# A change to a kernel

A Trainium2 kernel in Tile for eight cores. Each change is traced through the code before it is run; then its result is given, and at the end why.

## The inputs

From the reference program:

~~~python
D_MODEL = 1024
BATCH = 1
SEQ = 256
DEPTH = 2
GRID_W = 64
N_MEM = 256
HEAD_DIM = 64
NORM_EPS = 1e-6
MEM_HEADS = 4
MEM_DIM = MEM_HEADS * HEAD_DIM
MIX_DIM = D_MODEL - MEM_DIM
NA_HEADS = MIX_DIM // HEAD_DIM
NA_WIN_H = 8
NA_WIN_W = 16
NA_QBLK_W = 16
NA_KBLK_W = NA_QBLK_W + NA_WIN_W
NA_IN = 3 * MIX_DIM + MEM_DIM
GLA_HEADS = 4
GLA_DK = MIX_DIM // 2 // GLA_HEADS
GLA_DV = MIX_DIM // GLA_HEADS
GLA_GATE_RANK = 16
GLA_TAU = 16.0
GLA_CHUNK = 64
GLA_IN = 2 * GLA_HEADS * GLA_DK + 2 * MIX_DIM + 2 * GLA_GATE_RANK + MEM_DIM
N_GROUPS = 4
EXPERTS_PER_GROUP = 8
N_EXPERTS = N_GROUPS * EXPERTS_PER_GROUP
TOP_K = 2
EXPERT_FF = 512
MOE_BLOCK = 256
N_NA_LAYERS = (DEPTH + 1) // 2
N_GLA_LAYERS = DEPTH // 2
kernel_name = "hybrid_na_gla_hmoe_encoder"
_drawn_inputs = setup_float32
def setup_float32(seed: int = 0) -> dict:
    key = jax.random.key(0)
    ks = jax.random.split(key, 21)
    nrm = lambda k, shape, s: jax.random.normal(k, shape, jnp.float32) * s
    D = D_MODEL
    return {
        "x": nrm(ks[0], (BATCH, SEQ, D), 1.0),
        "mem": nrm(ks[1], (BATCH, N_MEM, D), 1.0),
        "mem_norm": 1.0 + nrm(ks[2], (D,), 0.02),
        "final_norm": 1.0 + nrm(ks[3], (D,), 0.02),
        "norm_mix": 1.0 + nrm(ks[4], (DEPTH, D), 0.02),
        "norm_ffn": 1.0 + nrm(ks[5], (DEPTH, D), 0.02),
        "w_mem_kv": nrm(ks[6], (DEPTH, D, 2 * MEM_DIM), D ** -0.5),
        "w_out": nrm(ks[7], (DEPTH, D, D), D ** -0.5),
        "na_w_in": nrm(ks[8], (N_NA_LAYERS, D, NA_IN), D ** -0.5),
        "na_rpb": nrm(ks[9], (N_NA_LAYERS, NA_HEADS, 2 * NA_WIN_H - 1, 2 * NA_WIN_W - 1), 0.1),
        "gla_w_in": nrm(ks[10], (N_GLA_LAYERS, D, GLA_IN), D ** -0.5),
        "gla_gate_up": nrm(ks[11], (N_GLA_LAYERS, 2, GLA_GATE_RANK, GLA_HEADS * GLA_DK), GLA_GATE_RANK ** -0.5),
        "gla_gate_bias": nrm(ks[12], (N_GLA_LAYERS, 2, GLA_HEADS * GLA_DK), 0.1),
        "gla_out_norm": 1.0 + nrm(ks[13], (N_GLA_LAYERS, GLA_DV), 0.02),
        "moe_w_group": nrm(ks[14], (DEPTH, D, N_GROUPS), D ** -0.5),
        "moe_b_group": nrm(ks[15], (DEPTH, N_GROUPS), 0.01),
        "moe_w_router": nrm(ks[16], (DEPTH, D, N_EXPERTS), D ** -0.5),
        "moe_b_router": nrm(ks[17], (DEPTH, N_EXPERTS), 0.01),
        "moe_w1": nrm(ks[18], (DEPTH, N_EXPERTS, D, EXPERT_FF), D ** -0.5),
        "moe_w3": nrm(ks[19], (DEPTH, N_EXPERTS, D, EXPERT_FF), D ** -0.5),
        "moe_w2": nrm(ks[20], (DEPTH, N_EXPERTS, EXPERT_FF, D), EXPERT_FF ** -0.5),
    }
def setup_float32(seed=0):
    import zlib
    import numpy as np
    out = dict(_drawn_inputs(seed))
    spreads = {}
    factors = {'mem_norm': 8.0,
     'final_norm': 27.043,
     'moe_b_group': 29.672,
     'na_rpb': 4.206,
     'gla_gate_up': 4.6,
     'gla_gate_bias': 8.0,
     'gla_out_norm': 31.44,
     'moe_b_router': 8.0,
     'norm_ffn': 2.672}
    for name, (base, spread) in spreads.items():
        noise = np.random.default_rng([zlib.crc32(name.encode()), seed]).standard_normal(out[name].shape)
        drawn = base * np.exp(spread * noise) if base else spread * noise
        out[name] = __import__('jax').numpy.asarray(drawn.astype(out[name].dtype))
    for name, factor in factors.items():
        out[name] = (out[name] * factor).astype(out[name].dtype)
    return out
def setup_inputs():
    return {k: jnp.asarray(v).astype(jnp.bfloat16) for k, v in setup_float32(0).items()}
~~~

## The kernel

This version passes the check below. Parts that the changes do not touch are left out, as marked.

~~~python
import numpy as np
from concourse import mybir
import concourse.bass as bass
A8 = ("core_a", "core_b", "hbm")
BF, F32, F16 = mybir.dt.bfloat16, mybir.dt.float32, mybir.dt.float16
AF = mybir.ActivationFunctionType
OP = mybir.AluOpType
X = mybir.AxisListType.X
G8 = [list(range(8))]
EPS = 1e-6
NEG = -30000.0
def input_shard_spec():
    return {
        "moe_w1": (None, A8, None, None),
        "moe_w3": (None, A8, None, None),
        "moe_w2": (None, A8, None, None),
        "w_out": (None, None, A8),
        "moe_w_group": (None, A8, None),
        "moe_w_router": (None, A8, None),
    }
def _consts():
    i = np.arange(128)
    ident = np.eye(128, dtype=np.float32)
    J = np.zeros((128, 128), np.float32)
# ... lines 25 to 30 left out
    maskrev = np.concatenate([m[::-1], m[::-1]], 0)
    maskrev = np.tile(maskrev, (1, 4))
    U = (i[:, None] < i[None, :]).astype(np.float32)
    ones = np.ones((128, 128), np.float32)
    iota = np.tile(np.arange(64, dtype=np.float32)[None, :] - 64.0, (128, 1))
    MU = np.ones((128, 2, 256), np.float32)
    ML = np.zeros((128, 2, 64), np.float32)
# ... lines 38 to 46 left out
    return a.astype(ml_dtypes.bfloat16), b.astype(ml_dtypes.bfloat16)
def kernel(tc, ins, outs):
    with tc.manual_schedule():
        _program(tc, ins, outs)
def _program(tc, ins, outs):
    nc = tc.nc
    V, S, P, T, SY = nc.vector, nc.scalar, nc.gpsimd, nc.tensor, nc.sync
    ET = mybir.EngineType
    SYNC = mybir.DependencyInfo(mybir.DependencyClass.Sync, mybir.DependencyReason.DATA)
# ... lines 56 to 58 left out
    with (
        tc.tile_pool(name="sb", bufs=1) as sb,
        tc.tile_pool(name="wt", bufs=4) as wt,
        tc.tile_pool(name="ps", bufs=8, space=bass.MemoryType.PSUM) as pp,
    ):
        def t(shape, dt, name, tag=None):
            return sb.tile(shape, dt, name=name, tag=tag or name)
        def ps(shape, dt, name):
            return pp.tile(shape, dt, name=name, tag="ps")
        x = t([128, 2, 1024], BF, "x")
        mem = t([128, 2, 1024], BF, "mem")
        src = t([128, 2, 1024], BF, "src", "sl")
        CA = t([128, 640], BF, "CA")
        CB = t([128, 960], BF, "CB")
        grow = t([40, 128], BF, "grow")
# ... lines 74 to 76 left out
        S.preload_act_table_set("natural_log_exp_and_others")
        S.dma_start(out=CA[:], in_=dca[:, :])
        SY.dma_start(out=x[:, 1], in_=xv[:, 1])
        S.dma_start(out=grow[0:16, :], in_=ins["norm_mix"][:].rearrange("l (k p) -> (l k) p", p=128))
        S.dma_start(out=grow[16:32, :], in_=ins["norm_ffn"][:].rearrange("l (k p) -> (l k) p", p=128))
        S.dma_start(out=grow[32:40, :], in_=ins["mem_norm"][:].rearrange("(k p) -> k p", p=128))
        pid = SY.partition_id()
        pidv = V.partition_id()
        pidp = P.partition_id()
        wq = t([128, 8, 128], BF, "wq")
        wkk = t([128, 8, 128], BF, "wkk")
        wv = t([128, 8, 128], BF, "wv")
# ... lines 89 to 103 left out
        rb = t([128, 2, 2, 160], BF, "rb")
# ... lines 105 to 116 left out
        P.dma_start(out=wrt[:, :, 0:4], in_=ins["moe_w_group"][:].rearrange("l p f -> p l f"))
        P.dma_start(out=wrt[:, :, 4:36], in_=ins["moe_w_router"][:].rearrange("l p f -> p l f"))
        rbias = t([128, 2, 36], BF, "rbias")
        P.dma_start(out=rbias[:, :, 0:4], in_=ins["moe_b_group"][:].unsqueeze(0).to_broadcast([128, 2, 4]))
        P.dma_start(out=rbias[:, :, 4:36], in_=ins["moe_b_router"][:].unsqueeze(0).to_broadcast([128, 2, 32]))
        ident = CA[:, 0:128]
        maskrev = CA[:, 384:640]
# ... lines 124 to 126 left out
        MU = CB[:, 320:832].rearrange("p (j i) -> p j i", j=2)
        ML = CB[:, 832:960].rearrange("p (j i) -> p j i", j=2)
        W1, W3, W2 = {}, {}, {}
        flight = []
        DEPTH = 4
        def wload(dst, src):
            d = SY.dma_start(out=dst, in_=src)
            if len(flight) >= DEPTH:
                tc.add_manual_dep(d.ins, flight[-DEPTH].name, SYNC, reason="bounded weight loads in flight")
            flight.append(d.ins)
        def load_pair(l, pr):
            es = (2 * pr, 2 * pr + 1)
            for nm, D in (("w1", W1), ("w3", W3)):
                for e in es:
                    D[l, e] = wt.tile([128, 8, 512], BF, name=nm)
# ... lines 142 to 144 left out
            for e in es:
                W2[l, e] = wt.tile([128, 4, 1024], BF, name="w2")
# ... lines 147 to 172 left out
        gub = t([32, 2, 96], BF, "gub")
        gu = t([32, 2, 96], F32, "gu")
        P.memset(gub[:], 0.0)
        P.dma_start(out=gub[0:16, 0, :], in_=ins["gla_gate_up"][0, 0, :, bass.ds(hdp * 96, 96)])
        P.dma_start(out=gub[16:32, 1, :], in_=ins["gla_gate_up"][0, 1, :, bass.ds(hdp * 96, 96)])
        gbb = t([1, 2, 96], BF, "gbb")
        P.dma_start(out=gbb[:], in_=ins["gla_gate_bias"][:, :, bass.ds(hdp * 96, 96)])
        onb = t([128, 96], BF, "onb")
        P.dma_start(out=onb[:], in_=ins["gla_out_norm"][:, bass.ds((pidp % 2) * 96, 96)].to_broadcast([128, 96]))
        fnb = t([128, 128], BF, "fnb")
        P.dma_start(out=fnb[:], in_=ins["final_norm"][bass.ds(pidp * 128, 128)].unsqueeze(0).to_broadcast([128, 128]))
        epst = t([128, 1], F32, "epst")
        V.memset(epst[:], EPS)
        onesf = t([128, 128], F32, "onesf")
        V.memset(onesf[:], 1.0)
        onesr = t([1, 256], BF, "onesr")
        V.memset(onesr[:], 1.0)
        identf = t([128, 128], F32, "identf")
        V.tensor_copy(identf[:], ident)
        gT_ps = ps([128, 40], BF, "gT_ps")
        T.transpose(gT_ps[:], grow[:], ident[0:40, 0:40])
        gT = t([128, 40], F32, "gT")
        V.tensor_copy(gT[:], gT_ps[:])
        gmix0, gffn, gmem = gT[:, 0:8], (gT[:, 16:24], gT[:, 24:32]), gT[:, 32:40]
        gsrc = t([128, 8], F32, "gsrc")
        hi6v = (pidv + 2) // 8
        V.tensor_copy(gsrc[:], gT[:, bass.ds(hi6v * 32, 8)])
        junk = t([128, 1024], F32, "junk")
        junkv = t([128, 1024], BF, "junkv", "Tbig0")
        junk2 = t([128, 256], F32, "junk2")
        ssq = t([128, 6], F32, "ssq")
        rs4 = t([128, 6], F32, "rs4")
        S.activation(junk[:], x[:, 0], AF.Square, accum_out=ssq[:, 0:1])
        def psq(a, i, j):
            V.scalar_tensor_tensor(junkv[:], a[:, i], 1.0, a[:, i], OP.mult, OP.mult, accum_out=ssq[:, j:j + 1])
        xh = t([128, 8, 256], F16, "xh")
        xl = t([128, 8, 256], F16, "xl")
        sh = t([128, 8, 256], F16, "sh")
        sl = t([128, 8, 256], F16, "Tyrecv")
        def rsqrt(dst, src, n):
            S.activation(dst, src, AF.Ln, bias=epst[:], scale=1.0 / n)
            S.activation(dst, dst, AF.Exp, scale=-0.5)
        def hilo(k2, a, g, hi, lo):
            xp = ps([128, 2, 256], F32, "xp")
            for kk in range(2):
                k = 2 * k2 + kk
                for i in range(2):
                    T.matmul(xp[:, kk, 128 * i:128 * i + 128], a[:, i, 128 * k:128 * k + 128], ident, start=True, stop=True)
            for kk in range(2):
                k = 2 * k2 + kk
                S.activation(hi[:, k], xp[:, kk], AF.Copy, scale=g[:, k:k + 1])
            for kk in range(2):
                k = 2 * k2 + kk
                V.scalar_tensor_tensor(lo[:, k], xp[:, kk], g[:, k:k + 1], hi[:, k], OP.mult, OP.subtract)
        for k2 in range(4):
            hilo(k2, x, gmix0, xh, xl)
        S.activation(junk[:], x[:, 1], AF.Square, accum_out=ssq[:, 1:2])
        for k2 in range(4):
            hilo(k2, src, gsrc, sh, sl)
        S.activation(junk[:], src[:, 0], AF.Square, accum_out=ssq[:, 2:3])
# ... lines 233 to 235 left out
        rss = rs4[:, 2:4]
# ... lines 237 to 242 left out
        for k in range(8):
            T.matmul(k_ps[:], wkk[:, k], sh[:, k], start=(k == 0), stop=False)
            T.matmul(k_ps[:], wkk[:, k], sl[:, k], start=False, stop=(k == 7))
        def bcrow(cols, name):
            p = ps([128, 256], F32, name + "_ps")
            for i in range(2):
                T.matmul(p[:, 128 * i:128 * i + 128], cols[:, i:i + 1].to_broadcast([128, 128]), identf[:], start=True, stop=True)
            return p
        Js = t([128, 128], BF, "Js")
        V.tensor_copy(Js[:], CA[:, bass.ds(hi6v * 128 + 128, 128)])
        bias = t([128, 2, 2, 256], BF, "bias", "bias")
        for h in range(2):
            for qt in range(2):
                r0 = rb[:, h, qt, 0:157]
                win = bass.AP(r0.tensor, r0.offset, [list(r0.ap[0]), [31, 4], [1, 64]])
                V.tensor_tensor(bias[:, h, qt].rearrange("p (a b) -> p a b", a=4), win,
                                maskrev.rearrange("p (a b) -> p a b", a=4), OP.add)
        bcs_ps = bcrow(rss, "bcs")
        bcx_ps = bcrow(rsx, "bcx")
        qT = t([128, 256], F32, "qT")
        kT = t([128, 256], F32, "kT")
# ... lines 264 to 266 left out
        v0 = t([128, 2, 128], F16, "v0")
# ... lines 268 to 271 left out
        ident16 = t([128, 128], F16, "ident16")
# ... lines 273 to 276 left out
            for qt in range(2):
                T.matmul(s_ps[h][:, qt], qT[hh, 128 * qt:128 * qt + 128], kT[hh, :], start=True, stop=False)
                T.matmul(s_ps[h][:, qt], Js[:], bias[:, h, qt], start=False, stop=True)
        v_ps = ps([128, 2, 128], F32, "v_ps")
        for i in range(2):
            for k in range(8):
                T.matmul(v_ps[:, i], sh[:, k, 128 * i:128 * i + 128], wv[:, k], start=(k == 0), stop=False)
                T.matmul(v_ps[:, i], sl[:, k, 128 * i:128 * i + 128], wv[:, k], start=False, stop=(k == 7))
        nm = [t([128, 2], F32, f"nm{h}") for h in range(2)]
        sm = [t([128, 2], F32, f"sm{h}") for h in range(2)]
        pr_ = [t([128, 2, 256], F32, f"pr{h}") for h in range(2)]
# ... lines 288 to 291 left out
        for h in range(2):
            for qt in range(2):
                S.activation(pr_[h][:, qt], s_ps[h][:, qt], AF.Exp, bias=nm[h][:, qt:qt + 1], accum_out=sm[h][:, qt:qt + 1])
            S.activation(v0[:, h], v_ps[:, h], AF.Copy, scale=rss[:, h:h + 1])
        def norm_transpose(h):
            V.reciprocal(sm[h][:], sm[h][:])
            for qt in range(2):
                V.tensor_scalar(p16[h][:, qt], pr_[h][:, qt], sm[h][:, qt:qt + 1], None, OP.mult)
            tp = [ps([128, 256], F16, "tp") for kt in range(2)]
            for kt in range(2):
                for qt in range(2):
                    T.transpose(tp[kt][:, 128 * qt:128 * qt + 128], p16[h][:, qt, 128 * kt:128 * kt + 128], ident16[:])
            S.copy(pt[h][:, 0], tp[0][:])
            V.tensor_copy(pt[h][:, 1], tp[1][:])
        o_ps = ps([128, 256], F32, "o_ps")
        def pv(h):
            hh = slice(64 * h, 64 * h + 64)
            for kt in range(2):
                T.matmul(o_ps[hh, :], v0[:, kt, hh], pt[h][:, kt], start=(kt == 0), stop=(kt == 1))
        norm_transpose(0)
        pv(0)
        norm_transpose(1)
        pv(1)
        att0 = t([128, 256], F16, "att0")
        V.tensor_copy(att0[:], o_ps[:])
        def allgather(dst, src, pat="R p f -> S p R f"):
            with tc.collective(replica_groups=G8, shared_outs=[dst[:]], sems=1) as cc:
                inc = cc.remote_dma_broadcast_einops(dst[:], src[:], remote_sem=cc.sems[0], repeat=pat)
                cc.wait_inc(cc.sems[0], inc, acquire=[dst[:]])
        def alltoall(dst, src):
            with tc.collective(replica_groups=G8, shared_outs=[dst[:]], sems=1) as cc:
                inc = cc.remote_dma_broadcast_einops(dst[:], src[:], remote_sem=cc.sems[0], rearrange="R p S f -> S p R f")
                cc.wait_inc(cc.sems[0], inc, acquire=[dst[:]])
        att_all = t([128, 8, 256], F16, "att_all0", "sl")
        allgather(att_all, att0)
        xs = t([128, 2, 128], BF, "xs")
        V.tensor_copy(xs[:], x[:, :, bass.ds(pidv * 128, 128)])
        gslf = t([128, 4], F32, "gslf")
# ... lines 330 to 335 left out
        mT = t([128, 8, 256], F16, "mT", "xh")
        def mixer_tail(l, att_all, wo, res, resT):
            pT = ps([128, 256], F32, "pT")
            if l == 0:
                for i in range(2):
                    T.matmul(pT[:, 128 * i:128 * i + 128], xs[:, i], ident, start=(i == 0), stop=False, skip_group_check=True)
            for c in range(8):
                T.matmul(pT[:], wo[:, c], att_all[:, c], start=(l == 1 and c == 0), stop=(c == 7), skip_group_check=True)
            x1T = t([128, 256], F32, f"x1T{l}", "x1T0")
            sq = t([128, 256], F32, f"sq{l}", "Tsq")
            if l == 0:
                S.copy(x1T[:], pT[:])
                S.activation(sq[:], pT[:], AF.Square)
            else:
                V.tensor_tensor(x1T[:], pT[:], resT[:], OP.add)
                S.activation(sq[:], x1T[:], AF.Square)
            pN = ps([128, 2, 128], F32, "pN")
            for i in range(2):
                if l == 0:
                    T.matmul(pN[:, i], ident, xs[:, i], start=True, stop=False)
                for c in range(8):
                    T.matmul(pN[:, i], att_all[:, c, 128 * i:128 * i + 128], wo[:, c], start=(l == 1 and c == 0), stop=(c == 7))
                if i == 0:
                    lp = ps([128, 2, 37], F32, "lp")
                    for j in range(2):
                        T.matmul(lp[:, j, 0:36], x1T[:, 128 * j:128 * j + 128], gwr[:, l], start=True, stop=True)
                    for j in range(2):
                        T.matmul(lp[:, j, 36:37], sq[:, 128 * j:128 * j + 128], onesf[:, 0:1], start=True, stop=True)
                    pay = t([128, 2, 37], F32, f"pay{l}", "Tpay")
                    V.tensor_copy(pay[:], lp[:])
            x1 = t([128, 2, 128], F32, f"x1_{l}")
            x1h = t([128, 2, 128], F16, f"x1h{l}", "Tx1h")
            if l == 0:
                S.copy(x1h[:], pN[:])
                V.tensor_copy(x1[:], pN[:])
            else:
                V.tensor_tensor(x1[:], pN[:], res[:], OP.add)
                S.copy(x1h[:], x1[:])
            pall = t([128, 8, 74], F32, f"pall{l}", "Tpall")
            xall = t([128, 8, 256], F16, f"xall{l}", "sh")
            with tc.collective(replica_groups=G8, shared_outs=[pall[:], xall[:]], sems=2) as cc:
                i0 = cc.remote_dma_broadcast_einops(pall[:], pay[:].rearrange("p a b -> p (a b)"), remote_sem=cc.sems[0], repeat="R p f -> S p R f")
                i1 = cc.remote_dma_broadcast_einops(xall[:], x1h[:].rearrange("p a b -> p (a b)"), remote_sem=cc.sems[1], repeat="R p f -> S p R f")
                cc.wait_inc(cc.sems[0], i0, acquire=[pall[:]])
                cc.wait_inc(cc.sems[1], i1, acquire=[xall[:]])
            return x1, x1T, pall, xall
        def route(l, pall):
            lg = t([128, 2, 37], F32, f"lg{l}", "Tlg")
            V.tensor_reduce(lg[:].rearrange("p a b -> p (a b)"), pall[:].rearrange("p r c -> p c r"), X, OP.add)
            rst = t([128, 2], F32, f"rst{l}", "Trst")
            rsqrt(rst[:], lg[:, :, 36], 1024)
            L = t([128, 2, 36], F32, f"L{l}", "TL")
            for i in range(2):
                V.scalar_tensor_tensor(L[:, i], lg[:, i, 0:36], rst[:, i:i + 1], rbias[:, l], OP.mult, OP.add)
            gl, el = L[:, :, 0:4], L[:, :, 4:36]
# ... lines 391 to 437 left out
        def experts(l, Sx, rg, cm, pf, xall):
# ... lines 439 to 448 left out
                        S.activation(xg[:, k], gp[:, kk], AF.Copy, scale=gffn[l][:, k:k + 1])
                    else:
                        V.tensor_scalar(xg[:, k], gp[:, kk], gffn[l][:, k:k + 1], None, OP.mult)
            svp = ps([128, 2, 5], F32, "svp")
            for pr in range(2):
                for i in range(2):
                    T.matmul(svp[:, pr], Sx[:, i, 128 * pr:128 * pr + 128], rg[:, i], start=(i == 0), stop=(i == 1))
            wp = ps([128, 2, 256], F16, "wp")
            for pr in range(2):
                for i in range(2):
                    T.transpose(wp[:, pr, 128 * i:128 * i + 128], Sx[:, i, 128 * pr:128 * pr + 128], ident16[:])
            sv = t([128, 2, 2], F32, f"sv{l}", "Tsv")
            V.tensor_copy(sv[:, :, 0], svp[:, :, 0])
            for pr in range(2):
                for j in range(2):
                    V.tensor_copy(sv[64 * j:64 * j + 64, pr, 1:2], svp[64 * j:64 * j + 64, pr, 1 + 2 * pr + j:2 + 2 * pr + j])
            wg = t([128, 2, 256], F16, f"wg{l}", "Twg")
            V.tensor_copy(wg[:], wp[:])
            over = nc.values_load(cm[0:1, 0:1], engines=[ET.PE, ET.Activation, ET.DVE, ET.SP], min_val=0, max_val=256,
                                  skip_runtime_bounds_check_because="a count of the 256 tokens")
            ysb = t([128, 2, 1024], F16, f"ysb{l}", "junk")
            cps = {}
            a1 = t([128, 512], F32, f"a1{l}", "Ta1")
            a2 = t([128, 512], F16, f"a2{l}", "Ta2")
            aT = t([128, 4, 128], F16, f"aT{l}", "TaT")
            for pr in range(2):
                es = (2 * pr, 2 * pr + 1)
                h1 = ps([128, 512], F32, "h1")
                h3 = ps([128, 512], F32, "h3")
                for dst, W in ((h1, W1), (h3, W3)):
                    for k in range(8):
                        for j, e in enumerate(es):
                            T.matmul(dst[64 * j:64 * j + 64, :], xg[:, k, 64 * e:64 * e + 64], W[l, e][:, k], start=(k == 0), stop=(k == 7))
                rsl, gsl_ = sv[:, pr, 0:1], sv[:, pr, 1:2]
                S.activation(a1[:], h1[:], AF.Silu, scale=rsl)
                for hh in range(2):
                    ap_ = ps([128, 2, 128], F16, "ap_")
                    c0 = slice(256 * hh, 256 * hh + 256)
                    V.scalar_tensor_tensor(a2[:, c0], h3[:, c0], rsl, a1[:, c0], OP.mult, OP.mult)
                    for f in (2 * hh, 2 * hh + 1):
                        T.transpose(ap_[:, f % 2], a2[:, 128 * f:128 * f + 128], ident16[:])
                    S.copy(aT[:, 2 * hh:2 * hh + 2], ap_[:])
                yys = [ps([128, 512], F32, "yy") for n in range(2)]
                for n in range(2):
                    yy = yys[n]
                    for f in range(4):
                        for j, e in enumerate(es):
                            T.matmul(yy[64 * j:64 * j + 64, :], aT[:, f, 64 * j:64 * j + 64], W2[l, e][:, f, 512 * n:512 * n + 512], start=(f == 0), stop=(f == 3))
                for n in range(2):
                    yy = yys[n]
                    if n == 0:
                        V.tensor_scalar(ysb[:, pr, 0:512], yy[:], gsl_, None, OP.mult)
                    else:
                        S.activation(ysb[:, pr, 512:1024], yy[:], AF.Copy, scale=gsl_)
                    for i in range(2):
                        if pr == 0:
                            cps[i, n] = ps([128, 512], F32, "cp")
                        T.matmul(cps[i, n][:], wg[:, pr, 128 * i:128 * i + 128], ysb[:, pr, 512 * n:512 * n + 512], start=(pr == 0), stop=(pr == 1))
            ysend = t([128, 8, 256], F16, f"ysend{l}", "x")
            for n in range(2):
                for i in range(2):
                    dst = ysend[:, 4 * n:4 * n + 4, 128 * i:128 * i + 128]
# ... lines 511 to 518 left out
            with tc.If(over > 64):
                for b in (64, 192):
                    for e in range(4):
# ... lines 522 to 530 left out
                        svp = ps([128, 5], F32, "svp")
# ... lines 532 to 534 left out
                        h1 = ps([128, 512], F32, "h1")
                        h3 = ps([128, 512], F32, "h3")
                        for dst, nm_ in ((h1, "moe_w1"), (h3, "moe_w3")):
                            for hh in range(2):
                                SY.dma_start(out=fw[:], in_=ins[nm_][l, e, 512 * hh:512 * hh + 512].rearrange("(k p) f -> p k f", p=128))
                                for k in range(4):
                                    T.matmul(dst[:], xg[:, 4 * hh + k, 0:128], fw[:, k], start=(hh == 0 and k == 0), stop=(hh == 1 and k == 3))
                        S.activation(a1[:], h1[:], AF.Silu, scale=svx[:, 0:1])
                        V.scalar_tensor_tensor(a2[:], h3[:], svx[:, 0:1], a1[:], OP.mult, OP.mult)
                        ap_ = ps([128, 4, 128], F16, "ap_")
                        for f in range(4):
                            T.transpose(ap_[:, f], a2[:, 128 * f:128 * f + 128], ident16[:])
                        V.tensor_copy(aT[:], ap_[:])
                        wp = ps([128, 256], F16, "wp")
# ... lines 549 to 553 left out
                            yy = ps([128, 512], F32, "yy")
# ... lines 555 to 564 left out
            alltoall(yrecv, ysend)
            return yrecv
        x1, x1T, pall, xall = mixer_tail(0, att_all, wo0, None, None)
        for i in range(2):
            S.activation(junk[:], mem[:, i], AF.Square, accum_out=ssq[:, 4 + i:5 + i])
        mT = t([128, 8, 256], F16, "mT", "xh")
        for k2 in range(4):
            xp = ps([128, 2, 256], F32, "xp")
# ... lines 573 to 575 left out
                    T.matmul(xp[:, kk, 128 * i:128 * i + 128], mem[:, i, 128 * k:128 * k + 128], ident, start=True, stop=True)
            for kk in range(2):
                k = 2 * k2 + kk
                V.tensor_scalar(mT[:, k], xp[:, kk], gmem[:, k:k + 1], None, OP.mult)
        rt = route(0, pall)
        yrecv = experts(0, *rt, xall)
        rsqrt(rsm, ssq[:, 4:6], 1024)
        bcm_ps = bcrow(rsm, "bcm")
        S.copy(bcm[0:64], bcm_ps[0:64])
        mk_ps = ps([128, 256], F32, "mk_ps")
        for k in range(8):
# ... lines 587 to 593 left out
        mv = t([128, 2, 32], F16, "mv")
        for i in range(2):
            V.tensor_scalar(mv[:, i], mv_ps[:, i], rsm[:, i:i + 1], None, OP.mult)
        V.tensor_copy(gu[:], gub[:])
        x2T = t([128, 256], F32, "x2T", "qT")
        yT = ps([128, 256], F32, "yT")
        for i in range(2):
            for r in range(8):
                T.matmul(yT[:, 128 * i:128 * i + 128], yrecv[:, r, 128 * i:128 * i + 128], ident16[:], start=(r == 0), stop=(r == 7))
        V.tensor_tensor(x2T[:], yT[:], x1T[:], OP.add)
        pay2 = t([128, 130], F32, "pay2", "Tpay")
        sq2 = t([128, 256], F32, "sq2", "Tsq")
        S.activation(sq2[:], x2T[:], AF.Square)
        V.tensor_scalar(pay2[:].bitcast(F16)[:, 0:256], x2T[:], gslf[:, 2:3], None, OP.mult)
        s2 = ps([128, 2], F32, "s2")
        for i in range(2):
            T.matmul(s2[:, i:i + 1], sq2[:, 128 * i:128 * i + 128], onesf[:, 0:1], start=True, stop=True)
        V.tensor_copy(pay2[:, 128:130], s2[:])
        hall = t([128, 8, 130], F32, "hall", "sh")
        allgather(hall, pay2)
        yn = ps([128, 2, 128], F32, "yn")
        for r in range(8):
            T.matmul(yn[:].rearrange("p a b -> p (a b)"), ident16[:], yrecv[:, r], start=(r == 0), stop=(r == 7))
        x2 = t([128, 2, 128], F32, "x2", "kT")
        V.tensor_tensor(x2[:], yn[:], x1[:], OP.add)
        hT = [hall[:].bitcast(F16)[:, k, 0:256] for k in range(8)]
        s1 = t([128, 2], F32, "s1")
        V.tensor_reduce(s1[:], hall[:][:, :, 128:130].rearrange("p r i -> p i r"), X, OP.add)
# ... lines 622 to 630 left out
        V.tensor_tensor(rtok[:], r_ps[:], rs1[:].unsqueeze(2).to_broadcast([128, 2, 32]), OP.mult)
        def projT(cols, m, name):
            p = ps([128, 256], F32, name)
            for k in range(8):
                T.matmul(p[0:m], wl[:, k, cols:cols + m], hT[k], start=(k == 0), stop=(k == 7))
            return p
# ... lines 637 to 662 left out
        for qt in range(2):
# ... lines 664 to 672 left out
        C = t([96, 514], F32, "C")
        V.memset(C[:, 257:258], 0.0)
        V.tensor_copy(k1[:], gk_ps[0:96])
        def cview(off, dims):
            a = C[:]
            return bass.AP(a.tensor, a.offset + off, [list(a.ap[0])] + [list(z) for z in dims])
        def c4(ap):
            return ap.rearrange("p (a b) -> p a b", b=64)
        nref = t([96, 2, 3], F32, "nref")
        D = t([96, 2, 256], F32, "D", "Tbig2")
        DK = t([96, 2, 192], F32, "DK", "Tbig3")
        EQ = t([96, 2, 256], F32, "EQ", "junk")
        EK = t([96, 2, 256], F32, "EK", "xl")
# ... lines 686 to 701 left out
        def stv(d, J):
            w = sq_[d, J].stop - sq_[d, J].start
            return st[:, d, so_[d, J]:so_[d, J] + w]
        def half(ch):
            return slice(64 * (ch % 2), 64 * (ch % 2) + 64)
# ... lines 707 to 741 left out
        AT = t([128, 2, 256], F16, "AT")
# ... lines 743 to 747 left out
        for qt in range(2):
# ... lines 749 to 763 left out
        for qt in range(2):
# ... lines 765 to 785 left out
        att_all = t([128, 8, 256], F16, "att_all1", "sl")
        allgather(att_all, att1)
        x3, x3T, pall, xall = mixer_tail(1, att_all, wo1, x2, x2T)
        rt = route(1, pall)
        yrecv = experts(1, *rt, xall)
        yn = ps([128, 2, 128], F32, "yn")
        for r in range(8):
            T.matmul(yn[:].rearrange("p a b -> p (a b)"), ident16[:], yrecv[:, r], start=(r == 0), stop=(r == 7))
        x4 = t([128, 2, 128], F32, "x4", "kT")
        V.tensor_tensor(x4[:], yn[:], x3[:], OP.add)
        pay4 = t([128, 130], F32, "pay4", "Tpay")
        for i in range(2):
            S.activation(junk2[:, 128 * i:128 * i + 128], x4[:, i], AF.Square, accum_out=pay4[:][:, 128 + i:129 + i])
        V.tensor_tensor(pay4[:].bitcast(F16)[:, 0:256].rearrange("p (a b) -> p a b", a=2), x4[:],
                        fnb[:].unsqueeze(1).to_broadcast([128, 2, 128]), OP.mult)
        fall = t([128, 8, 130], F32, "fall", "sh")
        allgather(fall, pay4)
# ... lines 803 to 810 left out
        S.dma_start(out=outs[0][0, 128:256, :], in_=ob[:, 1])
~~~

## The check

Each version is built for the chip and then run in the instruction-level simulator with its race detector on. The run must end, and the outputs must be finite and agree with the reference within bounds. A version can fail by a data race, a semaphore race, a deadlock, NaN or inf, wrong values, a read of memory that it has not written, or a refusal by the build. The simulator fills memory that was never written with NaN and refuses most reads of bytes that still belong to an earlier tile. Tile gives a tile its slot at its first write; tiles of one tag take their slots in the order in which the code first writes them, while other ready work may be reordered; a deadlock over slots is found when the kernel is built.

## Change 1, to the kernel above

~~~diff
--- before.py
+++ after.py
@@ -65,6 +65,12 @@
             return sb.tile(shape, dt, name=name, tag=tag or name)
         def ps(shape, dt, name):
             return pp.tile(shape, dt, name=name, tag="ps")
+        wz = t([128, 512], BF, "wz")
+        V.memset(wz[:], 0.0)
+        def warm(n):
+            w = ps([128, 512], F32, "w")
+            for _ in range(n):
+                T.matmul(w[:], wz[:, 0:128], wz[:], start=True, stop=True)
         x = t([128, 2, 1024], BF, "x")
         mem = t([128, 2, 1024], BF, "mem")
         src = t([128, 2, 1024], BF, "src", "sl")
@@ -77,9 +83,9 @@
         S.preload_act_table_set("natural_log_exp_and_others")
         S.dma_start(out=CA[:], in_=dca[:, :])
         SY.dma_start(out=x[:, 1], in_=xv[:, 1])
-        S.dma_start(out=grow[0:16, :], in_=ins["norm_mix"][:].rearrange("l (k p) -> (l k) p", p=128))
-        S.dma_start(out=grow[16:32, :], in_=ins["norm_ffn"][:].rearrange("l (k p) -> (l k) p", p=128))
-        S.dma_start(out=grow[32:40, :], in_=ins["mem_norm"][:].rearrange("(k p) -> k p", p=128))
+        P.dma_start(out=grow[0:16, :], in_=ins["norm_mix"][:].rearrange("l (k p) -> (l k) p", p=128))
+        P.dma_start(out=grow[16:32, :], in_=ins["norm_ffn"][:].rearrange("l (k p) -> (l k) p", p=128))
+        P.dma_start(out=grow[32:40, :], in_=ins["mem_norm"][:].rearrange("(k p) -> k p", p=128))
         pid = SY.partition_id()
         pidv = V.partition_id()
         pidp = P.partition_id()
@@ -189,6 +195,7 @@
         V.memset(onesr[:], 1.0)
         identf = t([128, 128], F32, "identf")
         V.tensor_copy(identf[:], ident)
+        warm(7)
         gT_ps = ps([128, 40], BF, "gT_ps")
         T.transpose(gT_ps[:], grow[:], ident[0:40, 0:40])
         gT = t([128, 40], F32, "gT")
@@ -226,6 +233,16 @@
                 V.scalar_tensor_tensor(lo[:, k], xp[:, kk], g[:, k:k + 1], hi[:, k], OP.mult, OP.subtract)
         for k2 in range(4):
             hilo(k2, x, gmix0, xh, xl)
+            if k2 == 2:
+                Js = t([128, 128], BF, "Js")
+                V.tensor_copy(Js[:], CA[:, bass.ds(hi6v * 128 + 128, 128)])
+                bias = t([128, 2, 2, 256], BF, "bias", "bias")
+                for h in range(2):
+                    for qt in range(2):
+                        r0 = rb[:, h, qt, 0:157]
+                        win = bass.AP(r0.tensor, r0.offset, [list(r0.ap[0]), [31, 4], [1, 64]])
+                        V.tensor_tensor(bias[:, h, qt].rearrange("p (a b) -> p a b", a=4), win,
+                                        maskrev.rearrange("p (a b) -> p a b", a=4), OP.add)
         S.activation(junk[:], x[:, 1], AF.Square, accum_out=ssq[:, 1:2])
         for k2 in range(4):
             hilo(k2, src, gsrc, sh, sl)
@@ -243,20 +260,17 @@
         for k in range(8):
             T.matmul(k_ps[:], wkk[:, k], sh[:, k], start=(k == 0), stop=False)
             T.matmul(k_ps[:], wkk[:, k], sl[:, k], start=False, stop=(k == 7))
+        v_ps = [ps([128, 128], F32, "v_ps") for i in range(2)]
+        def v_proj(i):
+            for k in range(8):
+                T.matmul(v_ps[i][:], sh[:, k, 128 * i:128 * i + 128], wv[:, k], start=(k == 0), stop=False)
+                T.matmul(v_ps[i][:], sl[:, k, 128 * i:128 * i + 128], wv[:, k], start=False, stop=(k == 7))
+        v_proj(0)
         def bcrow(cols, name):
             p = ps([128, 256], F32, name + "_ps")
             for i in range(2):
                 T.matmul(p[:, 128 * i:128 * i + 128], cols[:, i:i + 1].to_broadcast([128, 128]), identf[:], start=True, stop=True)
             return p
-        Js = t([128, 128], BF, "Js")
-        V.tensor_copy(Js[:], CA[:, bass.ds(hi6v * 128 + 128, 128)])
-        bias = t([128, 2, 2, 256], BF, "bias", "bias")
-        for h in range(2):
-            for qt in range(2):
-                r0 = rb[:, h, qt, 0:157]
-                win = bass.AP(r0.tensor, r0.offset, [list(r0.ap[0]), [31, 4], [1, 64]])
-                V.tensor_tensor(bias[:, h, qt].rearrange("p (a b) -> p a b", a=4), win,
-                                maskrev.rearrange("p (a b) -> p a b", a=4), OP.add)
         bcs_ps = bcrow(rss, "bcs")
         bcx_ps = bcrow(rsx, "bcx")
         qT = t([128, 256], F32, "qT")
@@ -277,11 +291,7 @@
             for qt in range(2):
                 T.matmul(s_ps[h][:, qt], qT[hh, 128 * qt:128 * qt + 128], kT[hh, :], start=True, stop=False)
                 T.matmul(s_ps[h][:, qt], Js[:], bias[:, h, qt], start=False, stop=True)
-        v_ps = ps([128, 2, 128], F32, "v_ps")
-        for i in range(2):
-            for k in range(8):
-                T.matmul(v_ps[:, i], sh[:, k, 128 * i:128 * i + 128], wv[:, k], start=(k == 0), stop=False)
-                T.matmul(v_ps[:, i], sl[:, k, 128 * i:128 * i + 128], wv[:, k], start=False, stop=(k == 7))
+        v_proj(1)
         nm = [t([128, 2], F32, f"nm{h}") for h in range(2)]
         sm = [t([128, 2], F32, f"sm{h}") for h in range(2)]
         pr_ = [t([128, 2, 256], F32, f"pr{h}") for h in range(2)]
@@ -292,7 +302,7 @@
         for h in range(2):
             for qt in range(2):
                 S.activation(pr_[h][:, qt], s_ps[h][:, qt], AF.Exp, bias=nm[h][:, qt:qt + 1], accum_out=sm[h][:, qt:qt + 1])
-            S.activation(v0[:, h], v_ps[:, h], AF.Copy, scale=rss[:, h:h + 1])
+            S.activation(v0[:, h], v_ps[h][:], AF.Copy, scale=rss[:, h:h + 1])
         def norm_transpose(h):
             V.reciprocal(sm[h][:], sm[h][:])
             for qt in range(2):
@@ -313,7 +323,7 @@
         norm_transpose(1)
         pv(1)
         att0 = t([128, 256], F16, "att0")
-        V.tensor_copy(att0[:], o_ps[:])
+        S.copy(att0[:], o_ps[:])
         def allgather(dst, src, pat="R p f -> S p R f"):
             with tc.collective(replica_groups=G8, shared_outs=[dst[:]], sems=1) as cc:
                 inc = cc.remote_dma_broadcast_einops(dst[:], src[:], remote_sem=cc.sems[0], repeat=pat)
@@ -336,25 +346,24 @@
         mT = t([128, 8, 256], F16, "mT", "xh")
         def mixer_tail(l, att_all, wo, res, resT):
             pT = ps([128, 256], F32, "pT")
+            pN = ps([128, 2, 128], F32, "pN")
             if l == 0:
                 for i in range(2):
                     T.matmul(pT[:, 128 * i:128 * i + 128], xs[:, i], ident, start=(i == 0), stop=False, skip_group_check=True)
+                T.matmul(pN[:].rearrange("p a b -> p (a b)"), ident, xs[:].rearrange("p a b -> p (a b)"), start=True, stop=False, skip_group_check=True)
+            else:
+                T.matmul(pT[:], identf[:], resT[:], start=True, stop=False, skip_group_check=True)
+                T.matmul(pN[:].rearrange("p a b -> p (a b)"), identf[:], res[:].rearrange("p a b -> p (a b)"), start=True, stop=False, skip_group_check=True)
+            warm(6)
             for c in range(8):
-                T.matmul(pT[:], wo[:, c], att_all[:, c], start=(l == 1 and c == 0), stop=(c == 7), skip_group_check=True)
+                T.matmul(pT[:], wo[:, c], att_all[:, c], start=False, stop=(c == 7), skip_group_check=True)
             x1T = t([128, 256], F32, f"x1T{l}", "x1T0")
             sq = t([128, 256], F32, f"sq{l}", "Tsq")
-            if l == 0:
-                S.copy(x1T[:], pT[:])
-                S.activation(sq[:], pT[:], AF.Square)
-            else:
-                V.tensor_tensor(x1T[:], pT[:], resT[:], OP.add)
-                S.activation(sq[:], x1T[:], AF.Square)
-            pN = ps([128, 2, 128], F32, "pN")
+            S.copy(x1T[:], pT[:])
+            S.activation(sq[:], pT[:], AF.Square)
             for i in range(2):
-                if l == 0:
-                    T.matmul(pN[:, i], ident, xs[:, i], start=True, stop=False)
                 for c in range(8):
-                    T.matmul(pN[:, i], att_all[:, c, 128 * i:128 * i + 128], wo[:, c], start=(l == 1 and c == 0), stop=(c == 7))
+                    T.matmul(pN[:, i], att_all[:, c, 128 * i:128 * i + 128], wo[:, c], start=False, stop=(c == 7), skip_group_check=True)
                 if i == 0:
                     lp = ps([128, 2, 37], F32, "lp")
                     for j in range(2):
@@ -365,12 +374,8 @@
                     V.tensor_copy(pay[:], lp[:])
             x1 = t([128, 2, 128], F32, f"x1_{l}")
             x1h = t([128, 2, 128], F16, f"x1h{l}", "Tx1h")
-            if l == 0:
-                S.copy(x1h[:], pN[:])
-                V.tensor_copy(x1[:], pN[:])
-            else:
-                V.tensor_tensor(x1[:], pN[:], res[:], OP.add)
-                S.copy(x1h[:], x1[:])
+            S.copy(x1h[:], pN[:])
+            V.tensor_copy(x1[:], pN[:])
             pall = t([128, 8, 74], F32, f"pall{l}", "Tpall")
             xall = t([128, 8, 256], F16, f"xall{l}", "sh")
             with tc.collective(replica_groups=G8, shared_outs=[pall[:], xall[:]], sems=2) as cc:
@@ -381,9 +386,11 @@
             return x1, x1T, pall, xall
         def route(l, pall):
             lg = t([128, 2, 37], F32, f"lg{l}", "Tlg")
-            V.tensor_reduce(lg[:].rearrange("p a b -> p (a b)"), pall[:].rearrange("p r c -> p c r"), X, OP.add)
+            pv4 = pall[:].rearrange("p r (i c) -> p i c r", i=2)
             rst = t([128, 2], F32, f"rst{l}", "Trst")
+            V.tensor_reduce(lg[:, :, 36], pv4[:, :, 36], X, OP.add)
             rsqrt(rst[:], lg[:, :, 36], 1024)
+            V.tensor_reduce(lg[:, :, 0:36], pv4[:, :, 0:36], X, OP.add)
             L = t([128, 2, 36], F32, f"L{l}", "TL")
             for i in range(2):
                 V.scalar_tensor_tensor(L[:, i], lg[:, i, 0:36], rst[:, i:i + 1], rbias[:, l], OP.mult, OP.add)
@@ -449,61 +456,75 @@
                         S.activation(xg[:, k], gp[:, kk], AF.Copy, scale=gffn[l][:, k:k + 1])
                     else:
                         V.tensor_scalar(xg[:, k], gp[:, kk], gffn[l][:, k:k + 1], None, OP.mult)
-            svp = ps([128, 2, 5], F32, "svp")
-            for pr in range(2):
-                for i in range(2):
-                    T.matmul(svp[:, pr], Sx[:, i, 128 * pr:128 * pr + 128], rg[:, i], start=(i == 0), stop=(i == 1))
-            wp = ps([128, 2, 256], F16, "wp")
-            for pr in range(2):
-                for i in range(2):
-                    T.transpose(wp[:, pr, 128 * i:128 * i + 128], Sx[:, i, 128 * pr:128 * pr + 128], ident16[:])
-            sv = t([128, 2, 2], F32, f"sv{l}", "Tsv")
-            V.tensor_copy(sv[:, :, 0], svp[:, :, 0])
-            for pr in range(2):
-                for j in range(2):
-                    V.tensor_copy(sv[64 * j:64 * j + 64, pr, 1:2], svp[64 * j:64 * j + 64, pr, 1 + 2 * pr + j:2 + 2 * pr + j])
-            wg = t([128, 2, 256], F16, f"wg{l}", "Twg")
-            V.tensor_copy(wg[:], wp[:])
             over = nc.values_load(cm[0:1, 0:1], engines=[ET.PE, ET.Activation, ET.DVE, ET.SP], min_val=0, max_val=256,
                                   skip_runtime_bounds_check_because="a count of the 256 tokens")
             ysb = t([128, 2, 1024], F16, f"ysb{l}", "junk")
             cps = {}
-            a1 = t([128, 512], F32, f"a1{l}", "Ta1")
+            a1 = [t([128, 512], F32, f"a1{l}{p_}", f"Ta1{p_}") for p_ in range(2)]
             a2 = t([128, 512], F16, f"a2{l}", "Ta2")
             aT = t([128, 4, 128], F16, f"aT{l}", "TaT")
-            for pr in range(2):
+            sv = t([128, 2, 2], F32, f"sv{l}", "Tsv")
+            wg = t([128, 2, 256], F16, f"wg{l}", "Twg")
+            hps, yps = {}, {}
+            def slots():
+                svp = ps([128, 2, 5], F32, "svp")
+                for pr in range(2):
+                    for i in range(2):
+                        T.matmul(svp[:, pr], Sx[:, i, 128 * pr:128 * pr + 128], rg[:, i], start=(i == 0), stop=(i == 1))
+                wp = ps([128, 2, 256], F16, "wp")
+                for pr in range(2):
+                    for i in range(2):
+                        T.transpose(wp[:, pr, 128 * i:128 * i + 128], Sx[:, i, 128 * pr:128 * pr + 128], ident16[:])
+                V.tensor_copy(sv[:, :, 0], svp[:, :, 0])
+                for pr in range(2):
+                    for j in range(2):
+                        V.tensor_copy(sv[64 * j:64 * j + 64, pr, 1:2], svp[64 * j:64 * j + 64, pr, 1 + 2 * pr + j:2 + 2 * pr + j])
+                V.tensor_copy(wg[:], wp[:])
+            def up(pr, which):
                 es = (2 * pr, 2 * pr + 1)
-                h1 = ps([128, 512], F32, "h1")
-                h3 = ps([128, 512], F32, "h3")
-                for dst, W in ((h1, W1), (h3, W3)):
-                    for k in range(8):
-                        for j, e in enumerate(es):
-                            T.matmul(dst[64 * j:64 * j + 64, :], xg[:, k, 64 * e:64 * e + 64], W[l, e][:, k], start=(k == 0), stop=(k == 7))
-                rsl, gsl_ = sv[:, pr, 0:1], sv[:, pr, 1:2]
-                S.activation(a1[:], h1[:], AF.Silu, scale=rsl)
+                dst = hps[pr, which] = ps([128, 512], F32, "h")
+                W = W1 if which == 1 else W3
+                for k in range(8):
+                    for j, e in enumerate(es):
+                        T.matmul(dst[64 * j:64 * j + 64, :], xg[:, k, 64 * e:64 * e + 64], W[l, e][:, k], start=(k == 0), stop=(k == 7))
+                if which == 1:
+                    S.activation(a1[pr][:], dst[:], AF.Silu, scale=sv[:, pr, 0:1])
+            def act(pr):
                 for hh in range(2):
                     ap_ = ps([128, 2, 128], F16, "ap_")
                     c0 = slice(256 * hh, 256 * hh + 256)
-                    V.scalar_tensor_tensor(a2[:, c0], h3[:, c0], rsl, a1[:, c0], OP.mult, OP.mult)
+                    V.scalar_tensor_tensor(a2[:, c0], hps[pr, 3][:, c0], sv[:, pr, 0:1], a1[pr][:, c0], OP.mult, OP.mult)
                     for f in (2 * hh, 2 * hh + 1):
                         T.transpose(ap_[:, f % 2], a2[:, 128 * f:128 * f + 128], ident16[:])
                     S.copy(aT[:, 2 * hh:2 * hh + 2], ap_[:])
-                yys = [ps([128, 512], F32, "yy") for n in range(2)]
+            def down(pr):
+                es = (2 * pr, 2 * pr + 1)
                 for n in range(2):
-                    yy = yys[n]
+                    yy = yps[n] = ps([128, 512], F32, "yy")
                     for f in range(4):
                         for j, e in enumerate(es):
                             T.matmul(yy[64 * j:64 * j + 64, :], aT[:, f, 64 * j:64 * j + 64], W2[l, e][:, f, 512 * n:512 * n + 512], start=(f == 0), stop=(f == 3))
+                    if n == 0:
+                        V.tensor_scalar(ysb[:, pr, 0:512], yy[:], sv[:, pr, 1:2], None, OP.mult)
+                    else:
+                        S.activation(ysb[:, pr, 512:1024], yy[:], AF.Copy, scale=sv[:, pr, 1:2])
+            def comb(pr):
                 for n in range(2):
-                    yy = yys[n]
-                    if n == 0:
-                        V.tensor_scalar(ysb[:, pr, 0:512], yy[:], gsl_, None, OP.mult)
-                    else:
-                        S.activation(ysb[:, pr, 512:1024], yy[:], AF.Copy, scale=gsl_)
                     for i in range(2):
                         if pr == 0:
                             cps[i, n] = ps([128, 512], F32, "cp")
                         T.matmul(cps[i, n][:], wg[:, pr, 128 * i:128 * i + 128], ysb[:, pr, 512 * n:512 * n + 512], start=(pr == 0), stop=(pr == 1))
+            up(0, 1)
+            slots()
+            up(0, 3)
+            up(1, 1)
+            act(0)
+            down(0)
+            up(1, 3)
+            comb(0)
+            act(1)
+            down(1)
+            comb(1)
             ysend = t([128, 8, 256], F16, f"ysend{l}", "x")
             for n in range(2):
                 for i in range(2):
@@ -539,8 +560,8 @@
                                 SY.dma_start(out=fw[:], in_=ins[nm_][l, e, 512 * hh:512 * hh + 512].rearrange("(k p) f -> p k f", p=128))
                                 for k in range(4):
                                     T.matmul(dst[:], xg[:, 4 * hh + k, 0:128], fw[:, k], start=(hh == 0 and k == 0), stop=(hh == 1 and k == 3))
-                        S.activation(a1[:], h1[:], AF.Silu, scale=svx[:, 0:1])
-                        V.scalar_tensor_tensor(a2[:], h3[:], svx[:, 0:1], a1[:], OP.mult, OP.mult)
+                        S.activation(a1[0][:], h1[:], AF.Silu, scale=svx[:, 0:1])
+                        V.scalar_tensor_tensor(a2[:], h3[:], svx[:, 0:1], a1[0][:], OP.mult, OP.mult)
                         ap_ = ps([128, 4, 128], F16, "ap_")
                         for f in range(4):
                             T.transpose(ap_[:, f], a2[:, 128 * f:128 * f + 128], ident16[:])
@@ -565,8 +586,6 @@
             alltoall(yrecv, ysend)
             return yrecv
         x1, x1T, pall, xall = mixer_tail(0, att_all, wo0, None, None)
-        for i in range(2):
-            S.activation(junk[:], mem[:, i], AF.Square, accum_out=ssq[:, 4 + i:5 + i])
         mT = t([128, 8, 256], F16, "mT", "xh")
         for k2 in range(4):
             xp = ps([128, 2, 256], F32, "xp")
@@ -576,10 +595,41 @@
                     T.matmul(xp[:, kk, 128 * i:128 * i + 128], mem[:, i, 128 * k:128 * k + 128], ident, start=True, stop=True)
             for kk in range(2):
                 k = 2 * k2 + kk
-                V.tensor_scalar(mT[:, k], xp[:, kk], gmem[:, k:k + 1], None, OP.mult)
+                if k2 % 2 == 0:
+                    V.tensor_scalar(mT[:, k], xp[:, kk], gmem[:, k:k + 1], None, OP.mult)
+                else:
+                    S.activation(mT[:, k], xp[:, kk], AF.Copy, scale=gmem[:, k:k + 1])
+        warm(7)
         rt = route(0, pall)
         yrecv = experts(0, *rt, xall)
+        jm = t([128, 1024], BF, "jm", "Tbig2")
+        for i in range(2):
+            S.activation(jm[:], mem[:, i], AF.Square, accum_out=ssq[:, 4 + i:5 + i])
         rsqrt(rsm, ssq[:, 4:6], 1024)
+        V.tensor_copy(gu[:], gub[:])
+        x2T = t([128, 256], F32, "x2T", "qT")
+        yT = ps([128, 256], F32, "yT")
+        T.matmul(yT[:], identf[:], x1T[:], start=True, stop=False, skip_group_check=True)
+        warm(6)
+        for i in range(2):
+            for r in range(8):
+                T.matmul(yT[:, 128 * i:128 * i + 128], yrecv[:, r, 128 * i:128 * i + 128], ident16[:], start=False, stop=(r == 7), skip_group_check=True)
+        pay2 = t([128, 130], F32, "pay2", "Tpay")
+        sq2 = t([128, 256], F32, "sq2", "Tsq")
+        S.activation(sq2[:], yT[:], AF.Square)
+        V.tensor_scalar(pay2[:].bitcast(F16)[:, 0:256], yT[:], gslf[:, 2:3], None, OP.mult)
+        s2 = ps([128, 2], F32, "s2")
+        for i in range(2):
+            T.matmul(s2[:, i:i + 1], sq2[:, 128 * i:128 * i + 128], onesf[:, 0:1], start=True, stop=True)
+        V.tensor_copy(pay2[:, 128:130], s2[:])
+        hall = t([128, 8, 130], F32, "hall", "sh")
+        allgather(hall, pay2)
+        yn = ps([128, 2, 128], F32, "yn")
+        for r in range(8):
+            T.matmul(yn[:].rearrange("p a b -> p (a b)"), ident16[:], yrecv[:, r], start=(r == 0), stop=(r == 7))
+        V.tensor_copy(x2T[:], yT[:])
+        x2 = t([128, 2, 128], F32, "x2", "kT")
+        V.tensor_tensor(x2[:], yn[:], x1[:], OP.add)
         bcm_ps = bcrow(rsm, "bcm")
         S.copy(bcm[0:64], bcm_ps[0:64])
         mk_ps = ps([128, 256], F32, "mk_ps")
@@ -594,28 +644,6 @@
         mv = t([128, 2, 32], F16, "mv")
         for i in range(2):
             V.tensor_scalar(mv[:, i], mv_ps[:, i], rsm[:, i:i + 1], None, OP.mult)
-        V.tensor_copy(gu[:], gub[:])
-        x2T = t([128, 256], F32, "x2T", "qT")
-        yT = ps([128, 256], F32, "yT")
-        for i in range(2):
-            for r in range(8):
-                T.matmul(yT[:, 128 * i:128 * i + 128], yrecv[:, r, 128 * i:128 * i + 128], ident16[:], start=(r == 0), stop=(r == 7))
-        V.tensor_tensor(x2T[:], yT[:], x1T[:], OP.add)
-        pay2 = t([128, 130], F32, "pay2", "Tpay")
-        sq2 = t([128, 256], F32, "sq2", "Tsq")
-        S.activation(sq2[:], x2T[:], AF.Square)
-        V.tensor_scalar(pay2[:].bitcast(F16)[:, 0:256], x2T[:], gslf[:, 2:3], None, OP.mult)
-        s2 = ps([128, 2], F32, "s2")
-        for i in range(2):
-            T.matmul(s2[:, i:i + 1], sq2[:, 128 * i:128 * i + 128], onesf[:, 0:1], start=True, stop=True)
-        V.tensor_copy(pay2[:, 128:130], s2[:])
-        hall = t([128, 8, 130], F32, "hall", "sh")
-        allgather(hall, pay2)
-        yn = ps([128, 2, 128], F32, "yn")
-        for r in range(8):
-            T.matmul(yn[:].rearrange("p a b -> p (a b)"), ident16[:], yrecv[:, r], start=(r == 0), stop=(r == 7))
-        x2 = t([128, 2, 128], F32, "x2", "kT")
-        V.tensor_tensor(x2[:], yn[:], x1[:], OP.add)
         hT = [hall[:].bitcast(F16)[:, k, 0:256] for k in range(8)]
         s1 = t([128, 2], F32, "s1")
         V.tensor_reduce(s1[:], hall[:][:, :, 128:130].rearrange("p r i -> p i r"), X, OP.add)
@@ -788,15 +816,15 @@
         x3, x3T, pall, xall = mixer_tail(1, att_all, wo1, x2, x2T)
         rt = route(1, pall)
         yrecv = experts(1, *rt, xall)
-        yn = ps([128, 2, 128], F32, "yn")
+        yn = ps([128, 256], F32, "yn")
+        T.matmul(yn[:], identf[:], x3[:].rearrange("p a b -> p (a b)"), start=True, stop=False)
+        warm(6)
         for r in range(8):
-            T.matmul(yn[:].rearrange("p a b -> p (a b)"), ident16[:], yrecv[:, r], start=(r == 0), stop=(r == 7))
-        x4 = t([128, 2, 128], F32, "x4", "kT")
-        V.tensor_tensor(x4[:], yn[:], x3[:], OP.add)
+            T.matmul(yn[:], ident16[:], yrecv[:, r], start=False, stop=(r == 7))
         pay4 = t([128, 130], F32, "pay4", "Tpay")
         for i in range(2):
-            S.activation(junk2[:, 128 * i:128 * i + 128], x4[:, i], AF.Square, accum_out=pay4[:][:, 128 + i:129 + i])
-        V.tensor_tensor(pay4[:].bitcast(F16)[:, 0:256].rearrange("p (a b) -> p a b", a=2), x4[:],
+            S.activation(junk2[:, 128 * i:128 * i + 128], yn[:, 128 * i:128 * i + 128], AF.Square, accum_out=pay4[:][:, 128 + i:129 + i])
+        V.tensor_tensor(pay4[:].bitcast(F16)[:, 0:256].rearrange("p (a b) -> p a b", a=2), yn[:].rearrange("p (a b) -> p a b", a=2),
                         fnb[:].unsqueeze(1).to_broadcast([128, 2, 128]), OP.mult)
         fall = t([128, 8, 130], F32, "fall", "sh")
         allgather(fall, pay4)
~~~

### Trace

1. The diff, hunk by hunk.
 - `wz` (1,024 B per partition) and `warm(n)`: a PSUM tile `w` on tag `ps`, written n times and never read.
 - Three `grow` loads move from S to P.
 - `warm(7)` before `gT_ps`.
 - `Js` and `bias` move into the hilo loop at k2 == 2.
 - `v_ps` becomes two one-bank tiles; `v_proj(0)` goes before `bcrow`, `v_proj(1)` after the scores.
 - `v0` reads `v_ps[h]`; `att0` is copied on S.
 - `mixer_tail`: residuals enter `pT` and `pN` by identity matmuls; copies come from PSUM alone.
 - `route`: the reduce is split into column 36 and columns 0:36.
 - `experts`: recast into `up`, `slots`, `act`, `down`, `comb`; `a1` becomes two tiles, tags `Ta10` and `Ta11`.
 - Overflow branch uses `a1[0]`.
 - The squares of `mem` move behind experts, into `jm` on tag `Tbig2`; `mT` alternates V and S.
 - The `yT`/`pay2`/`hall`/`yn`/`x2` block moves ahead of `bcm_ps`; x1T enters `yT` by matmul.
 - Final `yn` absorbs x3; `x4` is gone.

2. `warm`. `V.memset(wz[:], 0.0)` precedes any `T.matmul(w[:], wz[:, 0:128], wz[:], ...)`. The output is 512 fp32 columns, 2 KiB, one bank; operands are bf16 with K = 128 and M = 128. Each matmul has start and stop, and nothing reads `w`. Could its bank hold up a later tile? Its only accessors are the n matmuls, so its release waits for the PE alone. It closes there.

3. `grow` on P: three plain copies to partitions 0:16, 16:32 and 32:40, one dtype. The Trainium skill's DMA page allows plain transfers from GpSimd. `gT_ps` reads all 40 rows, and all 40 are still written.

4. `Js` and `bias`. They read `hi6v`, `CA`, `rb` and `maskrev`. `hi6v = (pidv + 2) // 8` is set before `gsrc`, hence before the loop. The fills of `rb` lie in omitted lines ahead of the loop, so both old and new positions come after them. `hilo` returns before the block, so V has no half-finished pair. Consumers of `Js` and `bias` are the score matmuls, still later.

5. `v_ps`. `v_proj(0)` reads `sh`, `sl` and `wv`, all written before `k_ps`. In first-write order the PSUM tiles are q, k, v0, bcs, bcx, s0, s1, v1: eight, with eight slots, even before q or k is released. One group per bank now, start at k == 0 of the `sh` product, 16 products each. `v_ps[h][:]` has the [128,128] shape that `v0[:, h]` needs. No fault.

6. `mixer_tail`. For l == 0 the first xs product into `pT` has start True and clears the bank bits; the second writes columns 128:256 with the bits clear and overwrites. The new `pN` product covers all 256 columns with start True, and ident.T @ xs equals xs. The eight `att_all` products per half then add, with start False. For l == 1, identf.T @ resT gives x2T, and likewise x2; both operands are fp32. `pT`, `pN`, `w` and `lp` take four banks. Would a second start clear an open group? `w` and `lp` are separate tiles, hence separate banks, and neither half of `pN` starts again.

7. `route`. `pv4` has free strides 37, 1 and 74 for i, c and r. Column 36 reduces [128,2,8] to [128,2]; columns 0:36 reduce [128,2,36,8] to [128,2,36]. Does the second reduce overwrite what S reads for `rsqrt`? S reads column 36 of each i, while V writes columns 0 to 35, so the bytes are disjoint. `L` reads only 0:36, after the reduce that writes them.

8. `experts`, call order: `up(0, 1)`, `slots()`, `up(0, 3)`, `up(1, 1)`, `act(0)` and so on. The new name to follow is `sv`: `sv = t([128, 2, 2], F32, f"sv{l}", "Tsv")` creates the tile and writes nothing. Its writers are in `slots`: `V.tensor_copy(sv[:, :, 0], svp[:, :, 0])` and the four copies of column 1.

9. First trip, `up(0, 1)`, pr = 0 and which = 1. It writes `hps[0, 1]` with 16 matmuls, then, inside the same function, `if which == 1: S.activation(a1[pr][:], dst[:], AF.Silu, scale=sv[:, pr, 0:1])`. That operand is `sv[:, 0, 0:1]`, 128 fp32 values. Has any line written them by then? Between the creation of `sv` and this call stand only the `wg` tile, the two dicts and function definitions. A `def` emits no instruction; `slots()` runs on the next line.

10. Could the dependency tracking turn the order round? The dependence is taken from the access history as instructions are traced: at the activation `sv` has no earlier write, so no read-after-write edge exists. The later `V.tensor_copy(sv...)` becomes a write after a read, which puts it behind the activation rather than ahead. The kernel also runs under `tc.manual_schedule()`. In the old code both copies of `sv` stood before the pair loop, so the edge existed. The tile gets its slot at its first write, which is in `slots()`, so the read precedes even the slot. On l == 0 there is no previous value of `sv0` to lend. On l == 1 the tag's bytes belong to `sv0`, another tile. The failure occurs on every schedule and every core.

11. The rest of that order. `up(1, 1)` comes after `slots()` and reads a written `sv[:, 1, 0:1]`. In PSUM: h01, svp, wp, h03, h11, two ap_, two yy, h13, four cp, two ap_, two yy. While the four cp are live, h13 and two ap_ make seven, and h13 goes before the last yy pair. `aT` and `a2` are rewritten in `act(1)` after `down(0)` has read `aT`; tile history orders that. `a1[0]` in the overflow branch has the old shape.

12. `jm` on `Tbig2`: 2,048 B, the same as `D` at 2×256×4. Other users of that tag before it, if any, are in omitted lines and are not guessed at. `rsqrt(rsm, ...)` follows both squares.

13. Moved `yT` block. x1T is written in `mixer_tail(0)`; the x1T product starts all 256 columns, and 16 products add with start False. `x2T` is copied from `yT` before `mixer_tail(1)` needs it. `hall` takes tag `sh` after `xall` was read in experts. `mT` in `xh` stays until `mk_ps` and `mv_ps`. The final `yn` uses the same pattern, and `pay4` reads it as [128,2,128]. These hold.

14. Weighing. One certain fault: the first Silu of layer 0 takes as its scale `sv` elements that no instruction has written, with the writers queued after it. Nothing earlier fails in the printed lines. Expected first symptom: refusal of a read of unwritten tile memory. If such a read were let through, NaN from unwritten bytes would come next, which ranks second; a build error on a tile with no slot ranks third.

Verdict before the run: it reads memory that it has not written, or goes out of bounds (chance of passing: 3 in 100).

### Result

The version read memory that it had not written, or went out of bounds.

~~~text
concourse.bass_interp.WorkerFailure: Worker process crashed during simulation: 1 (exit code 1), 2 (exit code 1), 3 (exit code 1), 4 (exit code 1), 5 (exit code 1), 6 (exit code 1), 7 (exit code 1), 8 (exit code 1)
Worker 1 raised RuntimeError: Attempt to read data for sbuf tensor sv0_760 (id: 122) accessed memory that's uninitialized
(The other workers' errors are in this exception's `raised`, and on stderr.)
~~~

## Trying a fix

Steps 8 to 10 found this fault: `sv0_760` is layer 0's `sv`, read by the Silu inside `up(0, 1)` before `slots()` writes it. The repair must trace each Silu after `slots()`; splitting it out of `up` keeps the early matmuls. `wg` has no such slip.

~~~diff
--- before.py
+++ after.py
@@ -488,6 +488,6 @@
                     for j, e in enumerate(es):
                         T.matmul(dst[64 * j:64 * j + 64, :], xg[:, k, 64 * e:64 * e + 64], W[l, e][:, k], start=(k == 0), stop=(k == 7))
-                if which == 1:
-                    S.activation(a1[pr][:], dst[:], AF.Silu, scale=sv[:, pr, 0:1])
+            def silu(pr):
+                S.activation(a1[pr][:], hps[pr, 1][:], AF.Silu, scale=sv[:, pr, 0:1])
             def act(pr):
                 for hh in range(2):
@@ -517,6 +517,8 @@
             up(0, 1)
             slots()
+            silu(0)
             up(0, 3)
             up(1, 1)
+            silu(1)
             act(0)
             down(0)
~~~

Both Silu calls now follow the writes of `sv`, so each has a read-after-write edge and `act` still finds `a1` written. The tile `hps[0, 1]` stays live across `svp` and `wp`, which makes three banks of eight, and the order of first writes is unchanged. The simulation stopped in layer 0's experts, so a race or a wrong value in the moved `yT` block or in layer 1 could still have been hidden; the trace found none there. Chance of passing: 86 in 100.

The patched version passed the check.

The pass confirms that moving the Silu calls behind `slots()` cures the fault, and shows no second one; the patched version was not run on a chip. "the order of first writes is unchanged" holds for the PSUM tiles alone: `sv` and `wg` are now first written before `a1[0]`. The early matmuls stay, and only the Silu's place inside `up` is given up. `silu(1)` could also follow `act(0)`. No moved hunk was tested alone.

## Why change 1 failed

Dependencies follow the access history in code order: a read traced before any write gets no read-after-write edge, and a later write is only placed behind it. Before the change, the copies that fill the scale stood ahead of the pair loop, and that order protected the Silu.

The values would be wrong on a chip too: the Trainium skill's ScalarE page has scale multiply every input before the function is applied, so the inputs of the first pair's Silu would be scaled by leftover bytes.

The trace in hindsight. The forecast before the first run was right. Step 9 decided it, by asking what had written the scale when `up(0, 1)` ran; step 10 closed the chance that tracking would reorder the copies. Both hold. Step 5 counts q, k and score tiles whose creation is left out, step 4 places the fills of `rb` in left-out lines, and step 12 leaves the other users of `Tbig2` open. The first result settles the ranking in step 14: the build let the read through and the simulator refused it at layer 0. The patched version keeps the moves in steps 2 to 7, 12 and 13 and passes, which closes those doubts for the simulator alone, and for the moves together.

To carry over. When straight-line code is regrouped into helper functions, write out the call order and check that everything a helper reads, scalar scales included, is written by an instruction traced before the read, in an earlier call, in the same call or in the code around them; creating the tile writes nothing.
